# Retention rotary embedding: half-swap moved from permutation matmuls to SBUF-to-SBUF DMAs, sign folded into the sine table

A Trainium2 kernel in raw Bass, reviewed for correctness before it was run.

## The reference

~~~python
import jax, jax.numpy as jnp
from jax import lax
import numpy as np
D_MODEL = 1024
BATCH = 1
SEQ = 1024
DEPTH = 2
PLE_DIM = 256
RET_HEADS = 6
RET_HEAD_DIM = 64
RET_WIDTH = RET_HEADS * RET_HEAD_DIM
POOL_WINDOWS = (2, 4, 8, 16)
POOL_GROUPS = len(POOL_WINDOWS)
POOL_GROUP_DIM = 64
POOL_WIDTH = POOL_GROUPS * POOL_GROUP_DIM
MLSTM_HEADS = 4
MLSTM_HEAD_DIM = 96
MLSTM_WIDTH = MLSTM_HEADS * MLSTM_HEAD_DIM
MLSTM_CONV = 4
MIX_WIDTH = RET_WIDTH + POOL_WIDTH + MLSTM_WIDTH
IN_WIDTH = 4 * RET_WIDTH + POOL_WIDTH + 4 * MLSTM_WIDTH + 2 * MLSTM_HEADS
CHUNK = 128
D_FF = -(-8 * D_MODEL // (3 * 256)) * 256
ROPE_BASE = 10000.0
EPS = 1e-6
kernel_name = "hybrid_retention_pool_mlstm_block"
def rmsnorm(x, g):
    xf = x.astype(jnp.float32)
    y = xf * lax.rsqrt(jnp.mean(xf * xf, axis=-1, keepdims=True) + EPS)
    return (y * g.astype(jnp.float32)).astype(x.dtype)
def head_norm(h, g):
    b, s, nh, d = h.shape
    mu = jnp.mean(h, axis=-1, keepdims=True)
    hc = h - mu
    var = jnp.mean(hc * hc, axis=-1, keepdims=True)
    y = (hc * lax.rsqrt(var + EPS)).reshape(b, s, nh * d)
    return y * g.astype(jnp.float32)
def rope(x, pos):
    half = x.shape[-1] // 2
    inv = ROPE_BASE ** (-jnp.arange(half, dtype=jnp.float32) / half)
    ang = pos.astype(jnp.float32)[..., None] * inv
    cos = jnp.cos(ang)[:, :, None, :]
    sin = jnp.sin(ang)[:, :, None, :]
    x1, x2 = x[..., :half], x[..., half:]
    return jnp.concatenate([x1 * cos - x2 * sin, x1 * sin + x2 * cos], axis=-1)
def to_chunks(x):
    b, s, nh, d = x.shape
    return x.reshape(b, s // CHUNK, CHUNK, nh, d).transpose(0, 3, 1, 2, 4)
def from_chunks(y):
    b, nh, nc, c, d = y.shape
    return y.transpose(0, 2, 3, 1, 4).reshape(b, nc * c, nh, d)
def causal_conv(x, w, bias):
    k, c = w.shape
    y = lax.conv_general_dilated(
        x, w[:, None, :].astype(x.dtype), window_strides=(1,),
        padding=((k - 1, 0),), dimension_numbers=("NWC", "WIO", "NWC"),
        feature_group_count=c)
    return y + bias.astype(x.dtype)
def retention(q, k, v, g, pos, gn_gain):
    f32 = jnp.float32
    b, s, _ = q.shape
    nh, d = RET_HEADS, RET_HEAD_DIM
    qh = rope(q.reshape(b, s, nh, d).astype(f32), pos)
    kh = rope(k.reshape(b, s, nh, d).astype(f32), pos) * (d ** -0.5)
    vh = v.reshape(b, s, nh, d).astype(f32)
    log_gamma = jnp.log1p(-(2.0 ** (-5.0 - jnp.arange(nh, dtype=f32))))
    qc, kc, vc = to_chunks(qh), to_chunks(kh), to_chunks(vh)
    idx = jnp.arange(CHUNK, dtype=f32)
    rel = idx[:, None] - idx[None, :]
    decay = jnp.where(rel >= 0, jnp.exp(log_gamma[:, None, None] * jnp.maximum(rel, 0.0)), 0.0)
    scores = jnp.einsum('bhncd,bhnsd->bhncs', qc, kc) * decay[None, :, None]
    y_intra = jnp.einsum('bhncs,bhnse->bhnce', scores, vc)
    zeta = jnp.exp(log_gamma[:, None] * (CHUNK - 1 - idx))
    kv = jnp.einsum('bhncd,bhnce->bhnde', kc * zeta[None, :, None, :, None], vc)
    chunk_decay = jnp.exp(log_gamma * CHUNK)[None, :, None, None]
    def step(r, kv_n):
        return chunk_decay * r + kv_n, r
    _, r_prev = lax.scan(step, jnp.zeros((b, nh, d, d), f32), jnp.moveaxis(kv, 2, 0))
    r_prev = jnp.moveaxis(r_prev, 0, 2)
    xi = jnp.exp(log_gamma[:, None] * (idx + 1.0))
    y_cross = jnp.einsum('bhncd,bhnde->bhnce', qc, r_prev) * xi[None, :, None, :, None]
    y = head_norm(from_chunks(y_intra + y_cross), gn_gain)
    return (jax.nn.silu(g.astype(f32)) * y).astype(q.dtype)
def pool_mix(u, w_pool, pool_scale):
    f32 = jnp.float32
    b, s, _ = u.shape
    uf = u.astype(f32)
    csum = jnp.pad(lax.cumsum(uf, axis=1), ((0, 0), (1, 0), (0, 0)))
    t1 = jnp.arange(1, s + 1, dtype=f32)
    outs = []
    for gi, w in enumerate(POOL_WINDOWS):
        lo, hi = gi * POOL_GROUP_DIM, (gi + 1) * POOL_GROUP_DIM
        cs = csum[:, :, lo:hi]
        upper = cs[:, 1:]
        lower = jnp.pad(cs[:, :s + 1 - w], ((0, 0), (w - 1, 0), (0, 0)))
        count = jnp.minimum(t1, float(w))[None, :, None]
        outs.append((upper - lower) / count - uf[:, :, lo:hi])
    pooled = jnp.stack(outs, axis=2)
    mixed = jnp.einsum('bsgc,gcd->bsgd', pooled, w_pool.astype(f32)).reshape(b, s, POOL_WIDTH)
    return (mixed * pool_scale.astype(f32)).astype(u.dtype)
def mlstm(q, k, v, o, i_pre, f_pre, conv_w, conv_b, b_i, b_f, gn_gain):
    f32 = jnp.float32
    b, s, _ = q.shape
    nh, d = MLSTM_HEADS, MLSTM_HEAD_DIM
    qk = jax.nn.silu(causal_conv(jnp.concatenate([q, k], axis=-1).astype(f32), conv_w.astype(f32), conv_b))
    qh = qk[..., :MLSTM_WIDTH].reshape(b, s, nh, d) * (d ** -0.5)
    kh = qk[..., MLSTM_WIDTH:].reshape(b, s, nh, d)
    vh = v.reshape(b, s, nh, d).astype(f32)
    log_i = i_pre.astype(f32) + b_i.astype(f32)
    log_f = jax.nn.log_sigmoid(f_pre.astype(f32) + b_f.astype(f32))
    nc = s // CHUNK
    qc, kc, vc = to_chunks(qh), to_chunks(kh), to_chunks(vh)
    li = log_i.reshape(b, nc, CHUNK, nh).transpose(0, 3, 1, 2)
    lf = log_f.reshape(b, nc, CHUNK, nh).transpose(0, 3, 1, 2)
    bcum = lax.cumsum(lf, axis=3)
    b_last = bcum[..., -1]
    causal = jnp.tril(jnp.ones((CHUNK, CHUNK), dtype=bool))
    log_d = jnp.where(causal, bcum[..., :, None] - bcum[..., None, :] + li[..., None, :], -jnp.inf)
    log_w = b_last[..., None] - bcum + li
    a = jnp.max(log_w, axis=-1)
    kw = kc * jnp.exp(log_w - a[..., None])[..., None]
    kv_loc = jnp.einsum('bhncd,bhnce->bhnde', kw, vc)
    n_loc = jnp.sum(kw, axis=3)
    def step(carry, xs):
        c_st, n_st, m_st = carry
        kv_n, n_n, a_n, bl_n = xs
        m_new = jnp.maximum(bl_n + m_st, a_n)
        s_old = jnp.exp(bl_n + m_st - m_new)
        s_new = jnp.exp(a_n - m_new)
        c_new = s_old[..., None, None] * c_st + s_new[..., None, None] * kv_n
        n_new = s_old[..., None] * n_st + s_new[..., None] * n_n
        return (c_new, n_new, m_new), (c_st, n_st, m_st)
    init = (jnp.zeros((b, nh, d, d), f32), jnp.zeros((b, nh, d), f32), jnp.zeros((b, nh), f32))
    xs = (jnp.moveaxis(kv_loc, 2, 0), jnp.moveaxis(n_loc, 2, 0), jnp.moveaxis(a, 2, 0), jnp.moveaxis(b_last, 2, 0))
    _, (c_prev, n_prev, m_prev) = lax.scan(step, init, xs)
    c_prev = jnp.moveaxis(c_prev, 0, 2)
    n_prev = jnp.moveaxis(n_prev, 0, 2)
    m_prev = jnp.moveaxis(m_prev, 0, 2)
    log_inter = bcum + m_prev[..., None]
    m_row = jnp.maximum(log_inter, jnp.max(log_d, axis=-1))
    sc = jnp.einsum('bhncd,bhnsd->bhncs', qc, kc) * jnp.exp(log_d - m_row[..., None])
    inter = jnp.exp(log_inter - m_row)
    num = jnp.einsum('bhncs,bhnse->bhnce', sc, vc) + inter[..., None] * jnp.einsum('bhncd,bhnde->bhnce', qc, c_prev)
    den = jnp.sum(sc, axis=-1) + inter * jnp.einsum('bhncd,bhnd->bhnc', qc, n_prev)
    den = jnp.maximum(jnp.abs(den), jnp.exp(-m_row))
    h = head_norm(from_chunks(num / den[..., None]), gn_gain)
    return (jax.nn.sigmoid(o.astype(f32)) * h).astype(q.dtype)
def hybrid_layer(x, p_i, positions, norm_mix, w_in, ret_gn, pool_w, pool_scale,
                 conv_w, conv_b, b_igate, b_fgate, mlstm_gn, w_out, norm_ffn,
                 w_gate_up, w_down, norm_ple, w_ple_gate, w_ple_proj):
    h = rmsnorm(x, norm_mix)
    z = h @ w_in
    sizes = [RET_WIDTH] * 4 + [POOL_WIDTH] + [MLSTM_WIDTH] * 4 + [MLSTM_HEADS] * 2
    offs = np.cumsum(sizes)[:-1].tolist()
    (rq, rk, rv, rg, pu, mq, mk, mv, mo, mi, mf) = jnp.split(z, offs, axis=-1)
    y_ret = retention(rq, rk, rv, rg, positions, ret_gn)
    y_pool = pool_mix(pu, pool_w, pool_scale)
    y_ml = mlstm(mq, mk, mv, mo, mi, mf, conv_w, conv_b, b_igate, b_fgate, mlstm_gn)
    x = x + jnp.concatenate([y_ret, y_pool, y_ml], axis=-1) @ w_out
    h = rmsnorm(x, norm_ffn)
    gu = h @ w_gate_up
    x = x + (jax.nn.silu(gu[..., :D_FF]) * gu[..., D_FF:]) @ w_down
    hp = rmsnorm(x, norm_ple)
    x = x + jax.nn.sigmoid(hp @ w_ple_gate) * (p_i @ w_ple_proj)
    return x
def setup_inputs(seed: int = 0) -> dict:
    key = jax.random.key(seed)
    ks = jax.random.split(key, 24)
    f32 = jnp.float32
    def nrm(k, shape, scale):
        return jax.random.normal(k, shape, f32) * scale
    def gain(k, shape):
        return 1.0 + 0.05 * jax.random.normal(k, shape, f32)
    return {
        "x": nrm(ks[0], (BATCH, SEQ, D_MODEL), 1.0),
        "p": nrm(ks[1], (DEPTH, BATCH, SEQ, PLE_DIM), 1.0),
        "positions": jnp.broadcast_to(jnp.arange(SEQ, dtype=jnp.int32), (BATCH, SEQ)),
        "norm_mix": gain(ks[2], (DEPTH, D_MODEL)),
        "w_in": nrm(ks[3], (DEPTH, D_MODEL, IN_WIDTH), D_MODEL ** -0.5),
        "ret_gn": gain(ks[4], (DEPTH, RET_WIDTH)),
        "pool_w": nrm(ks[5], (DEPTH, POOL_GROUPS, POOL_GROUP_DIM, POOL_GROUP_DIM), POOL_GROUP_DIM ** -0.5),
        "pool_scale": gain(ks[6], (DEPTH, POOL_WIDTH)),
        "conv_w": nrm(ks[7], (DEPTH, MLSTM_CONV, 2 * MLSTM_WIDTH), MLSTM_CONV ** -0.5),
        "conv_b": nrm(ks[8], (DEPTH, 2 * MLSTM_WIDTH), 0.02),
        "b_igate": nrm(ks[9], (DEPTH, MLSTM_HEADS), 0.1),
        "b_fgate": jnp.broadcast_to(jnp.linspace(3.0, 6.0, MLSTM_HEADS, dtype=f32), (DEPTH, MLSTM_HEADS)) + nrm(ks[10], (DEPTH, MLSTM_HEADS), 0.1),
        "mlstm_gn": gain(ks[11], (DEPTH, MLSTM_WIDTH)),
        "w_out": nrm(ks[12], (DEPTH, MIX_WIDTH, D_MODEL), MIX_WIDTH ** -0.5),
        "norm_ffn": gain(ks[13], (DEPTH, D_MODEL)),
        "w_gate_up": nrm(ks[14], (DEPTH, D_MODEL, 2 * D_FF), D_MODEL ** -0.5),
        "w_down": nrm(ks[15], (DEPTH, D_FF, D_MODEL), D_FF ** -0.5),
        "norm_ple": gain(ks[16], (DEPTH, D_MODEL)),
        "w_ple_gate": nrm(ks[17], (DEPTH, D_MODEL, D_MODEL), D_MODEL ** -0.5),
        "w_ple_proj": nrm(ks[18], (DEPTH, PLE_DIM, D_MODEL), PLE_DIM ** -0.5),
        "norm_final": gain(ks[19], (D_MODEL,)),
    }
def reference(x, p, positions, norm_mix, w_in, ret_gn, pool_w, pool_scale,
              conv_w, conv_b, b_igate, b_fgate, mlstm_gn, w_out, norm_ffn,
              w_gate_up, w_down, norm_ple, w_ple_gate, w_ple_proj, norm_final):
    for i in range(DEPTH):
        x = hybrid_layer(x, p[i], positions, norm_mix[i], w_in[i], ret_gn[i],
                         pool_w[i], pool_scale[i], conv_w[i], conv_b[i],
                         b_igate[i], b_fgate[i], mlstm_gn[i], w_out[i],
                         norm_ffn[i], w_gate_up[i], w_down[i], norm_ple[i],
                         w_ple_gate[i], w_ple_proj[i])
    return rmsnorm(x, norm_final)
_drawn_inputs = setup_inputs
def setup_inputs(seed=0):
    import zlib
    import numpy as np
    out = dict(_drawn_inputs(seed))
    spreads = {}
    factors = {'conv_b': 4.099,
     'b_igate': 200.0,
     'mlstm_gn': 2.725,
     'norm_ple': 5.67,
     'ret_gn': 3.118,
     'pool_scale': 2.94}
    for name, (base, spread) in spreads.items():
        noise = np.random.default_rng([zlib.crc32(name.encode()), seed]).standard_normal(out[name].shape)
        drawn = base * np.exp(spread * noise) if base else spread * noise
        out[name] = __import__('jax').numpy.asarray(drawn.astype(out[name].dtype))
    for name, factor in factors.items():
        out[name] = (out[name] * factor).astype(out[name].dtype)
    return out
~~~

## The kernel before

This version passed the check below.

Parts that the change does not touch are left out, as marked.

~~~python
from contextlib import ExitStack
import numpy as np
import concourse.bass as bass
from concourse import mybir
F32 = mybir.dt.float32
F32R = mybir.dt.float32r
I32 = mybir.dt.int32
ACT = mybir.ActivationFunctionType
ALU = mybir.AluOpType
AX = mybir.AxisListType
P = 128
D = 1024
S = 1024
HALF = 512
DEPTH = 2
KC = D // P
PLE = 256
RH, RD = 6, 64
RW = RH * RD
PAIRS = RW // P
PW = 256
MH, MD = 4, 96
MW = MH * MD
MC = MW // P
CONV = 4
CHUNK = 128
NCH = S // CHUNK
DFF = 2816
FT = DFF // P
EPS = 1e-6
MSCALE = float(MD) ** -0.5
RSCALE = float(RD) ** -0.5
NSTD = 2
NBS = FT - NSTD
PARTS = [range(0, 8), range(8, 14), range(14, 22)]
U_GATES, U_MQ, U_MK, U_MV, U_MO, U_RG, U_POOL, U_RET, U_OUT, U_FFN = 0, 1, 4, 7, 10, 13, 16, 18, 27, 35
U_DN = U_FFN + 2 * NSTD
U_PROJ = U_DN + 8 * len(PARTS)
U_GATE = U_PROJ + 2
UNITS = U_GATE + 8
RING = 3
PRODUCTS = 7 * NBS
M_A11, M_A12, M_S2, M_S1, M_S3, M_S4, M_A22 = range(7)
BLOCKS = [(0, 0, 0, 96), (1, 0, 96, 128), (1, 1, 0, 64), (2, 1, 64, 128), (2, 2, 0, 32), (3, 2, 32, 128)]
MIX_ORDER = [5, 6, 7, 3, 4, 0, 1, 2]
EARLY = MIX_ORDER[:-1]
C_ID, C_ONE, C_PERM, C_CEN, C_MEAN, C_NEG = [i * P for i in range(6)]
C_DEC = 6 * P
C_XI = C_DEC + RH * P
C_ZETA = C_XI + PAIRS * P
C_GAM = C_ZETA + RH
C_INVC = C_GAM + PAIRS
C_INVW = C_INVC + 2 * 16
C_PART = C_INVW + 2
C_ALL = C_PART + 1
A_FFN, A_PLE, A_NEXT = 0, 8, 16
A_CW = 24
A_CB = A_CW + 6 * CONV
A_GB = A_CB + 6
A_RG = A_GB + 1
A_PS = A_RG + PAIRS
A_MG = A_PS + 2
A_PW = A_MG + MC
A_ALL = A_PW + 2 * P
def macro_schedule():
    m = [("norm",)] + [("unit", u) for u in range(U_MO)] + [("half", U_MO, 0), ("ml_cols",), ("half", U_MO, 1)]
# ... lines 67 to 86 left out
MACRO = macro_schedule()
# ... lines 88 to 92 left out
    return divmod(u - U_DN, 8)
def columns(u):
    return P * len(PARTS[part_of(u)[0]]) if U_DN <= u < U_PROJ else 1024
FILL0 = [sum(unit_fills(v) for v in range(u)) for u in range(UNITS + 1)]
FILLS = FILL0[UNITS]
FILLS_TOLD = FILLS - UNITS
STAGE_FILLS = {
    "ml_cols": lambda *a: [(("tt", b), b) for b in range(4)],
    "ml_a": lambda n: [(("tk", n), 0), (("tv", n), 1), (("ms", n), 3)],
    "ml_b": lambda n: [(("num", n), 0), (("int", n), 1)] + ([(("kv", n), 2)] if n < NCH - 1 else []),
    "ml_fin": lambda *a: [(("yt", j, h), (2 * j + h) % 4) for j in range(MC) for h in range(2)],
    "pool": lambda *a: [(("pm", j, h), 2 * j + h) for j in range(2) for h in range(2)],
    "rope": lambda p: [(("pk", p, 0), 0), (("pk", p, 1), 1), (("pq", p, 0), 2), (("pq", p, 1), 3)],
    "turn": lambda p: [(("kz", p, 0), 0), (("kz", p, 1), 1), (("vt", p, 0), 2), (("vt", p, 1), 3)],
    "scores": lambda p: [(("rs", p, e, h), 2 * e + h) for h in range(2) for e in range(2)],
    "state": lambda p: [(("rkv", p), 0)],
    "ret_y": lambda p: [(("ry", p, h), 1 + h) for h in range(2)],
    "spread": lambda p: [(("rv", p, 0), 3), (("rv", p, 1), 0)],
}
NORMS = {"norm": 0, "ffn": 1, "ple_proj": 2}
def norm_fills(i):
    return [(("sum", i, 0), 0), (("sum", i, 1), 1), (("row", i, 0), 2), (("row", i, 1), 3)]
def plan_aux():
    table, order, per_bank = {}, 0, [0] * 4
    for item in MACRO:
        if item[0] in NORMS:
            fills = norm_fills(NORMS[item[0]])
        elif item[0] in STAGE_FILLS:
            fills = STAGE_FILLS[item[0]](*item[1:])
        else:
            continue
        for name, bank in fills:
            table[name] = (bank, order, per_bank[bank])
            order += 1
            per_bank[bank] += 1
    return table, order, per_bank
AUX, AUX_FILLS, AUX_PER_BANK = plan_aux()
VEC_STEPS = 283
OUT_LAST = [m for m in range(4, KC)] + [m for m in range(4)]
FFN_PIECES = [(c, h) for c in range(KC) for h in range(2) if h == 0 or c % 2] + [(c, 1) for c in range(0, KC, 2)]
PLE_PIECES = [(c, h) for c in range(4, KC) for h in range(2)] + [(c, h) for h in range(2) for c in range(4)]
def plan_weights():
    loads, occupant, took, raw_before = [], [None] * 6, {}, {}
    at, unit_turn, block_turn, last_in = 0, 0, 0, [None] * 4
    landed, taken = {}, [0] * 4
    def load(key, slot):
        loads.append((key, slot))
        raw_before[key] = last_in[slot]
        last_in[slot] = key
        taken[slot] += 1
# ... lines 143 to 161 left out
LOADS, TOOK, RAW_BEFORE, LANDED = plan_weights()
ROW_OF = {key: t for t, (key, _) in enumerate(LOADS)}
# ... lines 164 to 170 left out
def build(nc, w_d, x_d, p_d, pos_d, const_d, par_d, early_d, out_d):
    spill_d = nc.dram_tensor("x_spill", (P, KC, S), F32, kind="Internal").ap()
    rows_d = nc.dram_tensor("rows_spill", (MH, S + NCH), F32, kind="Internal").ap()
    act_d = nc.dram_tensor("act_spill", (P, FT, S), F32, kind="Internal").ap()
    turns_d = nc.dram_tensor("turns_spill", (P, 2, S), F32, kind="Internal").ap()
    with ExitStack() as ctx:
        def sb(name, shape, dt=F32):
            return ctx.enter_context(nc.sbuf_tensor(name, shape, dt))[:]
        def sem(name):
            return ctx.enter_context(nc.semaphore(name))
        XB = 4 * KC * S
        WB = 30720
# ... lines 183 to 243 left out
        proj = ctx.enter_context(nc.psum_tensor("proj", [P, 4, HALF], F32))
        aux = ctx.enter_context(nc.psum_tensor("aux", [P, 4, HALF], F32))
# ... lines 246 to 284 left out
        act_stored = Signal(sem("act_stored"), 16 * FT)
        act_landed = [Signal(sem(f"act_landed{i}"), 32 if i < 4 else 16) for i in range(7)]
        act_hi_made = Signal(sem("act_hi_made"), FT)
        act_ready = Signal(sem("act_ready"), FT)
        turns_kept, turns_back = sem("turns_kept"), sem("turns_back")
        h_hi = Signal(sem("h_hi_made"), 64)
        h_ready = Signal(sem("h_ready"), 64)
        silu_made = Signal(sem("qk_ready"), 2 * MH)
        heads_moved = [Signal(sem(f"heads_moved{i}"), 96) for i in range(2)]
        rows_kept, ends_spread = Signal(sem("rows_kept"), 32), Signal(sem("ends_spread"), 16 * MH)
        d_rows = Signal(sem("d_rows_landed"), 16 * MH * NCH)
        d_log = Signal(sem("d_log_made"), NCH)
        row_act = Signal(sem("row_funcs"), 5)
        d_exp = Signal(sem("d_exp"), NCH)
        gated = Signal(sem("gate_funcs"), 6)
        rc_sig = Signal(sem("token_rstd"), 6)
        ml_rt = Signal(sem("ml_root"), 1)
        ret_rstd = Signal(sem("ret_rstd"), 2 * PAIRS)
        ret_sq = Signal(sem("ret_squares"), 2 * PAIRS)
        p_hi_made = Signal(sem("p_hi_made"), 2)
        p_ready = Signal(sem("p_ready"), 2)
        ple_sig = Signal(sem("ple_sigmoid"), 16)
        trig_spread = sem("trig_spread")
        result = sem("result")
        x_ple = Signal(sem("x_ple"), 16)
# ... lines 310 to 320 left out
        def filled_at(L, u, k):
            if k == unit_fills(u) - 1:
                return unit_done.at(L, u + 1)
            return fill_done.at(L, FILL0[u] - u + k + 1)
        def emptied_at(L, u, k):
            return emptied[bank(u, k)].at(L, (FILL0[u] + k) // 4 + 1)
        def free_at(L, u, k):
            return emptied[bank(u, k)].at(L, (FILL0[u] + k) // 4)
        def aux_at(L, name):
            return aux_done.at(L, AUX[name][1] + 1)
        def aux_read(name):
            return aux_emptied[AUX[name][0]].sem
        def aux_read_at(L, name):
            return aux_emptied[AUX[name][0]].at(L, AUX[name][2] + 1)
        def aux_free_at(L, name):
            return aux_emptied[AUX[name][0]].at(L, AUX[name][2])
        def mark_at(L, name):
# ... lines 338 to 396 left out
        def _(v):
# ... lines 398 to 607 left out
            def ml_b(L, n):
                E = MD + 1
# ... lines 610 to 656 left out
            def ml_fin(L):
                v.wait_ge(gated.sem, gated.at(L, 3))
                for j in range(MC):
                    for h in range(2):
                        name = ("yt", j, h)
                        v.wait_ge(aux_done.sem, aux_at(L, name))
                        o = mix[:, 5 + j, hs(h)]
                        v.scalar_tensor_tensor(o, abank(name), par[:, A_MG + j:A_MG + j + 1], o, ALU.mult,
                                               ALU.mult).then_inc(aux_read(name), 1)
            def shifted_add(L, dst, src, sh, r):
                v.tensor_copy(dst[r, 0:sh], src[r, 0:sh]).then_inc(vec_step.sem, 1)
                count()
                v.tensor_tensor(dst[r, sh:], src[r, sh:], src[r, 0:S - sh], ALU.add).then_inc(vec_step.sem, 1)
                v.wait_ge(vec_step.sem, step_at(L))
            def pool_sums(L):
                every, low, high = slice(0, P), slice(0, 64), slice(64, P)
                for j in range(2):
                    v.wait_ge(emptied[bank(U_POOL + j, 0)].sem, emptied_at(L, U_POOL + j, 0))
                    v.wait_ge(emptied[bank(U_POOL + j, 1)].sem, emptied_at(L, U_POOL + j, 1))
                    u, a, b = mix[:, 3 + j, :], pool_t[:, 0, :], pool_t[:, 1, :]
                    shifted_add(L, a, u, 1, every)
# ... lines 678 to 689 left out
                    v.tensor_tensor(tmp16[:, :], win[:, 0:16],
                                    const[:, C_INVC + 16 * j:C_INVC + 16 * j + 16], ALU.mult).then_inc(vec_step.sem, 1)
                    v.wait_ge(vec_step.sem, step_at(L))
                    v.tensor_tensor(tmp16[:, :], tmp16[:, :], u[:, 0:16], ALU.subtract).then_inc(vec_step.sem, 1)
                    v.wait_ge(vec_step.sem, step_at(L))
                    v.scalar_tensor_tensor(u, win, const[:, C_INVW + j:C_INVW + j + 1], u, ALU.mult,
                                           ALU.subtract).then_inc(vec_step.sem, 1)
                    v.wait_ge(vec_step.sem, step_at(L))
                    v.tensor_copy(u[:, 0:16], tmp16[:, :]).then_inc(vec_step.sem, 1)
                    v.wait_ge(vec_step.sem, step_at(L, ("pooled", j)))
            T0, QR, KR, QX, VT, KZ, SC0 = rw
            def rope(L, p):
                b = p % 2
                if p == 0:
                    v.wait_ge(trig_spread, 64)
                    if L > 0:
                        v.wait_ge(turns_back, 16)
                for which, name, dst in ((1, "pk", KR), (0, "pq", QR)):
                    u = U_RET + 3 * p + which
                    v.wait_ge(emptied[bank(u, 0)].sem, emptied_at(L, u, 0))
                    v.wait_ge(emptied[bank(u, 1)].sem, emptied_at(L, u, 1))
                    v.tensor_tensor(T0[:, :], rqkv[:, b, which, :], cosT[:, :], ALU.mult).then_inc(vec_step.sem, 1)
                    v.wait_ge(vec_step.sem, step_at(L, ("cos_part", p, which)))
                    for h in range(2):
                        v.wait_ge(aux_done.sem, aux_at(L, (name, p, h)))
                        v.tensor_tensor(dst[:, hs(h)], abank((name, p, h)), sinT[:, hs(h)],
                                        ALU.mult).then_inc(aux_emptied[AUX[(name, p, h)][0]].sem, 1)
                    for h in range(2):
                        v.wait_ge(aux_read((name, p, h)), aux_read_at(L, (name, p, h)))
                        v.tensor_tensor(dst[:, hs(h)], dst[:, hs(h)], T0[:, hs(h)], ALU.add).then_inc(vec_step.sem, 1)
                        v.wait_ge(vec_step.sem, step_at(L, ("roped", p, which, h)))
            def turn(L, p):
                for h in range(2):
                    name = ("kz", p, h)
                    v.wait_ge(aux_done.sem, aux_at(L, name))
                    src = abank(name).rearrange("p (n e d) -> p n e d", n=4, e=2)
                    dst = KZ[:, hs(h)].rearrange("p (n e d) -> p n e d", n=4, e=2)
                    for e in range(2):
                        ins = v.tensor_scalar(dst[:, :, e, :], src[:, :, e, :],
                                              const[:, C_ZETA + 2 * p + e:C_ZETA + 2 * p + e + 1], None, ALU.mult)
                        if e == 0:
                            ins.then_inc(vec_step.sem, 1)
# ... lines 732 to 734 left out
            def scores(L, p):
# ... lines 736 to 739 left out
                for h in range(2):
                    for e in range(2):
                        dst = SC0.rearrange("p (n c) -> p n c", c=P) if e == 0 else sc1[:, :, :]
                        dec = const[:, C_DEC + P * (2 * p + e):C_DEC + P * (2 * p + e) + P].unsqueeze(1).to_broadcast([P, 4, P])
                        name = ("rs", p, e, h)
                        v.wait_ge(aux_done.sem, aux_at(L, name))
                        v.tensor_tensor(dst[:, 4 * h:4 * h + 4, :], abank(name).rearrange("p (n c) -> p n c", c=P),
                                        dec, ALU.mult).then_inc(aux_read(name), 1)
            def state(L, p):
                v.memset(rst[:, 0, :], 0.0).then_inc(vec_step.sem, 1)
                v.wait_ge(vec_step.sem, step_at(L))
                v.wait_ge(aux_done.sem, aux_at(L, ("rkv", p)))
                kvp = abank(("rkv", p)).rearrange("p (n d) -> p n d", n=NCH)
                for n in range(NCH - 1):
# ... lines 754 to 758 left out
                    else:
                        ins.then_inc(aux_emptied[0].sem, 1)
            def spread(L, p):
                for h in range(2):
                    name = ("rv", p, h)
                    v.wait_ge(aux_read(("ry", p, h)), aux_read_at(L, ("ry", p, h)))
                    v.wait_ge(ret_rstd.sem, ret_rstd.at(L, 2 * p + h + 1))
                    v.scalar_tensor_tensor(T0[:, hs(h)], T0[:, hs(h)], par[:, A_RG + p:A_RG + p + 1],
                                           KZ[:, hs(h)], ALU.mult, ALU.mult).then_inc(vec_step.sem, 1)
                    v.wait_ge(vec_step.sem, step_at(L))
                    v.wait_ge(gated.sem, gated.at(L, 4 + p))
                    v.tensor_tensor(mix[:, p, hs(h)], mix[:, p, hs(h)], T0[:, hs(h)], ALU.mult).then_inc(vec_step.sem, 1)
                    v.wait_ge(vec_step.sem, step_at(L, ("ret_mix", p, h)))
            def mix_low(L, k, c, h):
# ... lines 773 to 1026 left out
        def _(a):
# ... lines 1028 to 1114 left out
            def ffn_down(L):
# ... lines 1116 to 1135 left out
                for j in range(16):
                    n, h = divmod(j, 2)
                    square(L, 16, j, lambda c, h, j: a.wait_ge(emptied[bank(U_DN + 16 + j // 2, h)].sem,
                                                               emptied_at(L, U_DN + 16 + j // 2, h)), OUT_LAST)
                    if n < 4:
# ... lines 1141 to 1145 left out
            for c in range(KC):
                a.dma_start(x[:, c, :], x_d[:, c, :]).then_inc(x_landed[c], 16)
            a.dma_start(const[:, :], const_d).then_inc(const_landed, 16)
            a.sem_inc(h_hi.sem, 16)
            a.sem_inc(sq_made.sem, 16)
            a.wait_ge(early_landed, 16)
            for c in range(KC):
                a.wait_ge(x_landed[c], 16)
                a.activation(hh[:, c, :], x[:, c, :], ACT.Copy, scale=mix_gain[:, c:c + 1]).then_inc(first_hi, 1)
                a.activation(mix[:, c, :], x[:, c, :], ACT.Square).then_inc(first_sq, 1)
            T0, QR, KR, QX, VT, KZ, SC0 = rw
            by = "p (n c) -> p n c"
            for L in range(DEPTH):
                a.wait_ge(gains_kept, L + 1)
                a.dma_start(par[:, :], par_d[L]).then_inc(par_landed, 16)
                kept_d = x_d if L == 0 else spill_d
                if L > 0:
                    a.dma_start(spill_d, x[:, :, :]).then_inc(spilled, 16)
                for item in MACRO:
                    what, args = item[0], item[1:]
                    if what == "norm":
                        if L > 0:
                            a.wait_ge(unit_done.sem, unit_done.at(L, 0))
                        for j in range(16 if L > 0 else 0):
                            h, c = divmod(j, 8)
# ... lines 1171 to 1178 left out
                    elif what == "unit":
# ... lines 1180 to 1194 left out
                        if u == U_MV + 1:
# ... lines 1196 to 1200 left out
                            a.activation(rows[96:96 + MH, 0, :], mix[0:MH, 4, :], ACT.Exp,
                                         scale=-1.0).then_inc(row_act.sem, 1)
                            a.wait_ge(vec_step.sem, mark_at(L, "pw_log"))
                            a.activation(rows[0:MH, 1, :], mix[0:MH, 3, :], ACT.Exp).then_inc(row_act.sem, 1)
                        if u == U_MV + 2:
                            for i in range(2 * MH):
                                for c in range(MC * (i // MH), MC * (i // MH) + min(i % MH, MC - 1) + 1):
                                    a.wait_ge(heads_moved[c % 2].sem, moved_at(L, c))
                                a.activation(qk[0:MD, i, :], qk[0:MD, i, :], ACT.Silu).then_inc(silu_made.sem, 1)
                            a.wait_ge(rows_kept.sem, rows_kept.at(L, 16))
                            for h in range(MH):
                                a.dma_start(dmat[:, h, :], rows_d[h, 0:P].partition_broadcast(P)).then_inc(d_rows.sem, 16)
                            a.wait_ge(vec_step.sem, mark_at(L, "rows_end"))
                            a.dma_start(rows_d[:, S:S + NCH], rows[32:32 + MH, 1, 0:NCH]).then_inc(rows_kept.sem, 16)
                            a.wait_ge(rows_kept.sem, rows_kept.at(L, 32))
                            for h in range(MH):
                                a.dma_start(so4[:, h, :], rows_d[h, S:S + NCH].partition_broadcast(P)).then_inc(ends_spread.sem, 16)
                            for i, table in enumerate((sinT, cosT) if L == 0 else ()):
                                a.wait_ge(trig_step, 9 + 7 * i)
                                for h in range(2):
                                    r = slice(64 * h, 64 * h + 64)
                                    a.activation(table[r, hs(h)], ang[r, 1 + i, :], ACT.Sin).then_inc(pre_act, 1)
                            for i, table in enumerate((sinT, cosT) if L == 0 else ()):
                                a.wait_ge(pre_act, 2 * i + 2)
                                for h in range(2):
                                    a.dma_start(table[64 - 64 * h:128 - 64 * h, hs(h)],
                                                table[64 * h:64 * h + 64, hs(h)]).then_inc(trig_spread, 16)
                    elif what == "ml_cols":
                        for b in range(4):
                            a.wait_ge(aux_done.sem, aux_at(L, ("tt", b)))
                            src = abank(("tt", b)).rearrange("p (n q h) -> p n q h", n=2, q=8)
                            a.activation(tt[:, 2 * b:2 * b + 2, :, :], src[:, :, 0:5, 0:MH],
                                         ACT.Copy).then_inc(aux_emptied[b].sem, 1)
                    elif what == "ml_a":
                        n = args[0]
                        a.wait_ge(aux_done.sem, aux_at(L, ("tv", n)))
                        if n == 0:
                            a.wait_ge(vec_step.sem, mark_at(L, "vx_ones"))
                        a.activation(vx[:, n % 2, :, 0:MD], abank(("tv", n))[:, 0:MW].rearrange("p (h d) -> p h d", h=MH),
                                     ACT.Copy).then_inc(aux_emptied[1].sem, 1)
                        a.wait_ge(d_log.sem, d_log.at(L, n + 1))
                        a.activation(dmat.rearrange("p h c -> p (h c)"), dmat.rearrange("p h c -> p (h c)"),
                                     ACT.Exp).then_inc(d_exp.sem, 1)
                        if n < NCH - 1:
                            a.wait_ge(aux_read(("ms", n)), aux_read_at(L, ("ms", n)))
                            for h in range(MH):
                                a.dma_start(dmat[:, h, :], rows_d[h, P * (n + 1):P * (n + 2)].partition_broadcast(P)).then_inc(d_rows.sem, 16)
                    elif what == "gate_funcs":
                        if L == 0:
                            a.wait_ge(trig_spread, 64)
                            a.dma_start(turns_d, turns[:, :, :]).then_inc(turns_kept, 16)
                        for i, c in enumerate((5, 6, 7, 0, 1, 2)):
                            u = U_MO + i
                            a.wait_ge(emptied[bank(u, 0)].sem, emptied_at(L, u, 0))
                            a.wait_ge(emptied[bank(u, 1)].sem, emptied_at(L, u, 1))
                            a.activation(mix[:, c, :], mix[:, c, :], ACT.Sigmoid if i < 3 else ACT.Silu).then_inc(gated.sem, 1)
                        a.wait_ge(vec_step.sem, mark_at(L, ("ml_var", NCH - 1)))
                        a.activation(stat[:, :, :], stat[:, :, :], ACT.Sqrt, bias=eps_c,
                                     scale=1.0 / MD).then_inc(ml_rt.sem, 1)
                    elif what == "pool":
                        for j in range(2):
                            for h in range(2):
                                name = ("pm", j, h)
                                a.wait_ge(aux_done.sem, aux_at(L, name))
                                a.activation(mix[:, 3 + j, hs(h)], abank(name), ACT.Copy,
                                             scale=par[:, A_PS + j:A_PS + j + 1]).then_inc(aux_read(name), 1)
                    elif what == "turn":
                        p = args[0]
                        for h in range(2):
                            name = ("vt", p, h)
                            a.wait_ge(aux_done.sem, aux_at(L, name))
                            a.activation(VT[:, hs(h)], abank(name), ACT.Copy).then_inc(aux_read(name), 1)
                        if p == PAIRS - 1:
                            a.wait_ge(vec_step.sem, mark_at(L, ("cos_part", p, 0)))
                            a.dma_start(x[:, 0:3, :], kept_d[:, 0:3, :]).then_inc(reloaded[1], 16)
                    elif what == "ret_y":
                        p = args[0]
                        for h in range(2):
                            name = ("ry", p, h)
                            a.wait_ge(aux_done.sem, aux_at(L, name))
                            a.activation(KR[:, hs(h)], abank(name), ACT.Square).then_inc(ret_sq.sem, 1)
                            a.activation(T0[:, hs(h)], abank(name), ACT.Copy).then_inc(aux_read(name), 1)
                        if p == PAIRS - 1:
                            a.dma_start(x[:, 6:8, :], kept_d[:, 6:8, :]).then_inc(reloaded[2], 16)
                    elif what == "spread":
                        p = args[0]
                        for h in range(2):
                            name = ("rv", p, h)
                            a.wait_ge(aux_done.sem, aux_at(L, name))
                            a.activation(KZ[:, hs(h)], abank(name), ACT.Ln, bias=eps_c).then_inc(aux_read(name), 1)
                            a.wait_ge(aux_read(name), aux_read_at(L, name))
                            a.activation(KZ[:, hs(h)], KZ[:, hs(h)], ACT.Exp, scale=-0.5).then_inc(ret_rstd.sem, 1)
                    elif what == "early_high":
                        a.dma_start(x[:, 3:6, :], kept_d[:, 3:6, :]).then_inc(reloaded[0], 16)
                        a.wait_ge(unit_done.sem, unit_done.at(L, U_OUT))
                        for i in range(14):
# ... lines 1297 to 1299 left out
                            elif c < 5:
                                a.wait_ge(aux_read(("pm", c - 3, h)), aux_read_at(L, ("pm", c - 3, h)))
                            else:
                                a.wait_ge(aux_read(("yt", c - 5, h)), aux_read_at(L, ("yt", c - 5, h)))
                            a.activation(hh[:, c, hs(h)], mix[:, c, hs(h)], ACT.Copy).then_inc(h_hi.sem, 1)
                    elif what == "mix_split":
# ... lines 1306 to 1309 left out
                    elif what == "out_units":
                        a.wait_ge(h_ready.sem, h_ready.at(L, 32))
                        for j in range(16):
                            c, h = divmod(j, 2)
                            square(L, 0, j, lambda c, h, j: a.wait_ge(emptied[bank(U_OUT + c, h)].sem,
                                                                      emptied_at(L, U_OUT + c, h)))
                            if h == 0 or c % 2:
# ... lines 1317 to 1319 left out
                        for j in range(4):
                            a.activation(sum_whole(2, j), x[:, 2 * j, hs(1)], ACT.Copy,
                                         scale=gain(2 * j)).then_inc(made_b12.sem, 1)
                        roots(L, 1)
                        rows_out(L, 1)
# ... lines 1325 to 1443 left out
        def _(pe):
# ... lines 1445 to 1587 left out
            for L in range(DEPTH):
                for item in MACRO:
# ... lines 1590 to 1613 left out
                    elif what == "ml_a":
# ... lines 1615 to 1628 left out
                        ins.then_inc(aux_done.sem, 1)
                        pe.wait_ge(aux_read(("ms", n)), aux_free_at(L, ("ms", n)))
                        for h in range(MH):
                            ins = pe.matmul(abank(("ms", n))[:, P * h:P * h + P], qk[0:MD, MH + h, cs], qk[0:MD, h, cs],
                                            start=True, stop=True)
                        ins.then_inc(aux_done.sem, 1)
                    elif what == "ml_b":
                        n = args[0]
                        cs, E = slice(P * n, P * n + P), MD + 1
                        pe.wait_ge(aux_read(("ms", n)), aux_read_at(L, ("ms", n)))
                        pe.wait_ge(aux_read(("tv", n)), aux_read_at(L, ("tv", n)))
                        pe.wait_ge(aux_read(("num", n)), aux_free_at(L, ("num", n)))
                        for h in range(MH):
                            ins = pe.matmul(abank(("num", n))[:, E * h:E * h + E], smat[:, h, :], vx[:, n % 2, h, :],
                                            start=True, stop=True)
                        ins.then_inc(aux_done.sem, 1)
                        if n > 0:
                            pe.wait_ge(aux_read(("kv", n - 1)), aux_read_at(L, ("kv", n - 1)))
                        else:
                            pe.wait_ge(vec_step.sem, mark_at(L, "c_zero"))
                        pe.wait_ge(aux_read(("int", n)), aux_free_at(L, ("int", n)))
                        for h in range(MH):
                            ins = pe.matmul(abank(("int", n))[:, E * h:E * h + E], qk[0:MD, h, cs], cst[0:MD, n % 2, h, :],
                                            start=True, stop=True)
                        ins.then_inc(aux_done.sem, 1)
                        if n < NCH - 1:
                            pe.wait_ge(aux_read(("tk", n)), aux_read_at(L, ("tk", n)))
                            pe.wait_ge(aux_read(("kv", n)), aux_free_at(L, ("kv", n)))
                            for h in range(MH):
                                ins = pe.matmul(abank(("kv", n))[0:MD, E * h:E * h + E], kw[:, h, :],
                                                vx[:, n % 2, h, :], start=True, stop=True)
                            ins.then_inc(aux_done.sem, 1)
                    elif what == "ml_fin":
                        for j in range(MC):
                            for h in range(2):
                                name = ("yt", j, h)
                                pe.wait_ge(vec_step.sem, mark_at(L, ("ml_y", 4 * h + 3)))
                                pe.wait_ge(aux_read(name), aux_free_at(L, name))
                                for n in range(4):
                                    ins = pe.transpose(abank(name)[:, P * n:P * n + P], vm[:, 4 * h + n, P * j:P * j + P], ident)
                                ins.then_inc(aux_done.sem, 1)
                    elif what == "pool":
                        for j in range(2):
                            pe.wait_ge(vec_step.sem, mark_at(L, ("pooled", j)))
                            for h in range(2):
                                name = ("pm", j, h)
                                pe.wait_ge(aux_read(name), aux_free_at(L, name))
                                pe.matmul(abank(name), par[:, A_PW + P * j:A_PW + P * j + P],
                                                   mix[:, 3 + j, hs(h)], start=True, stop=True).then_inc(aux_done.sem, 1)
                    elif what == "rope":
                        p = args[0]
                        for w, nm in ((1, "pk"), (0, "pq")):
                            for h in range(2):
                                pe.wait_ge(emptied[bank(U_RET + 3 * p + w, h)].sem, emptied_at(L, U_RET + 3 * p + w, h))
                                pe.wait_ge(aux_read((nm, p, h)), aux_free_at(L, (nm, p, h)))
                                pe.matmul(abank((nm, p, h)), const[:, C_PERM:C_PERM + P],
                                                   rqkv[:, p % 2, w, hs(h)], start=True, stop=True).then_inc(aux_done.sem, 1)
                    elif what == "turn":
                        p = args[0]
                        for h in range(2):
                            name = ("kz", p, h)
                            pe.wait_ge(vec_step.sem, mark_at(L, ("roped", p, 1, h)))
                            pe.wait_ge(aux_read(name), aux_free_at(L, name))
                            for n in range(4):
                                o = HALF * h + P * n
                                ins = pe.transpose(abank(name)[:, P * n:P * n + P], KR[:, o:o + P], ident)
                            ins.then_inc(aux_done.sem, 1)
                        for h in range(2):
                            name = ("vt", p, h)
                            pe.wait_ge(emptied[bank(U_RET + 3 * p + 2, h)].sem, emptied_at(L, U_RET + 3 * p + 2, h))
                            pe.wait_ge(aux_read(name), aux_free_at(L, name))
                            for n in range(4):
                                o = HALF * h + P * n
# ... lines 1702 to 1704 left out
                    elif what == "scores":
                        p = args[0]
                        pe.wait_ge(vec_step.sem, mark_at(L, ("roped", p, 0, 1)))
                        for h in range(2):
                            for e in range(2):
                                pe.wait_ge(aux_read(("rs", p, e, h)), aux_free_at(L, ("rs", p, e, h)))
                            for n in range(4):
                                o = HALF * h + P * n
# ... lines 1713 to 1718 left out
                    elif what == "state":
                        p = args[0]
                        name = ("rkv", p)
                        pe.wait_ge(aux_read(("vt", p, 1)), aux_read_at(L, ("vt", p, 1)))
                        pe.wait_ge(aux_read(("kz", p, 1)), aux_read_at(L, ("kz", p, 1)))
                        pe.wait_ge(aux_read(name), aux_free_at(L, name))
                        for n in range(NCH):
                            for e in range(2):
# ... lines 1727 to 1806 left out
                    elif what == "ple_gate":
                        for m in range(8):
                            for h in range(2):
                                ready = None
                                if m == 0:
                                    ready = lambda i, k, h=h: pe.wait_ge(h_ready.sem, h_ready.at(L, 48 + PLE_PIECES.index((k, h)) + 1))
                                narrow(L, U_GATE + m, h, ready=ready)
            sums(DEPTH, -16, 0)
            spread_rstd(DEPTH, 0)
def constants():
    c = np.zeros((P, C_ALL), np.float64)
    i = np.arange(P)
    c[:, C_ID:C_ID + P] = np.eye(P)
    c[:, C_ONE:C_ONE + P] = 1.0
    for m in range(P):
        if m % RD < RD // 2:
            c[m + RD // 2, C_PERM + m] = -1.0
        else:
            c[m - RD // 2, C_PERM + m] = 1.0
    same = (i[:, None] // RD == i[None, :] // RD) / float(RD)
    c[:, C_CEN:C_CEN + P] = np.eye(P) - same
    c[:, C_MEAN:C_MEAN + P] = same
    c[:, C_NEG:C_NEG + P] = np.where(i[:, None] <= i[None, :], 0.0, -1e30)
    gamma = 1.0 - 2.0 ** (-5.0 - np.arange(RH))
    for h in range(RH):
        rel = i[None, :] - i[:, None]
        c[:, C_DEC + P * h:C_DEC + P * h + P] = np.where(rel >= 0, RSCALE * gamma[h] ** np.maximum(rel, 0), 0.0)
        c[:, C_ZETA + h] = RSCALE * gamma[h] ** (CHUNK - 1 - i)
    for p in range(PAIRS):
        g = gamma[2 * p + i // RD]
        c[:, C_XI + P * p:C_XI + P * p + P] = g[:, None] ** (i[None, :] + 1)
# ... lines 1838 to 1885 left out
def kernel(x, p, positions, norm_mix, w_in, ret_gn, pool_w, pool_scale, conv_w, conv_b, b_igate, b_fgate,
# ... lines 1887 to 1920 left out
    args = [nc.dram_tensor(n, a.shape, mybir.dt.from_np(a.dtype), kind="ExternalInput").ap() for n, a in arrays.items()]
    out = nc.dram_tensor("out", (P, KC, S), F32, kind="ExternalOutput").ap()
# ... lines 1923 to 1927 left out
~~~

## The change

The rotary step of the retention heads needs each head's two 32-row halves exchanged. The old kernel did this with a signed permutation matmul on TensorE and read the result from PSUM. The new one has the ScalarE queue copy the halves by DMA into `QX` and `SC0`, which are idle at that point, and puts the minus sign into `sinT` through a per-partition scale column. This removes twelve fp32 matmuls and their PSUM fills per layer, and starts the exchange of the next pair as soon as the present pair's output matmuls are done.

~~~diff
--- before.py
+++ after.py
@@ -43,16 +43,17 @@
 M_A11, M_A12, M_S2, M_S1, M_S3, M_S4, M_A22 = range(7)
 BLOCKS = [(0, 0, 0, 96), (1, 0, 96, 128), (1, 1, 0, 64), (2, 1, 64, 128), (2, 2, 0, 32), (3, 2, 32, 128)]
 MIX_ORDER = [5, 6, 7, 3, 4, 0, 1, 2]
 EARLY = MIX_ORDER[:-1]
-C_ID, C_ONE, C_PERM, C_CEN, C_MEAN, C_NEG = [i * P for i in range(6)]
-C_DEC = 6 * P
+C_ID, C_ONE, C_CEN, C_MEAN, C_NEG = [i * P for i in range(5)]
+C_DEC = 5 * P
 C_XI = C_DEC + RH * P
 C_ZETA = C_XI + PAIRS * P
 C_GAM = C_ZETA + RH
 C_INVC = C_GAM + PAIRS
 C_INVW = C_INVC + 2 * 16
-C_PART = C_INVW + 2
+C_SIGN = C_INVW + 2
+C_PART = C_SIGN + 1
 C_ALL = C_PART + 1
 A_FFN, A_PLE, A_NEXT = 0, 8, 16
 A_CW = 24
 A_CB = A_CW + 6 * CONV
@@ -101,9 +102,8 @@
     "ml_a": lambda n: [(("tk", n), 0), (("tv", n), 1), (("ms", n), 3)],
     "ml_b": lambda n: [(("num", n), 0), (("int", n), 1)] + ([(("kv", n), 2)] if n < NCH - 1 else []),
     "ml_fin": lambda *a: [(("yt", j, h), (2 * j + h) % 4) for j in range(MC) for h in range(2)],
     "pool": lambda *a: [(("pm", j, h), 2 * j + h) for j in range(2) for h in range(2)],
-    "rope": lambda p: [(("pk", p, 0), 0), (("pk", p, 1), 1), (("pq", p, 0), 2), (("pq", p, 1), 3)],
     "turn": lambda p: [(("kz", p, 0), 0), (("kz", p, 1), 1), (("vt", p, 0), 2), (("vt", p, 1), 3)],
     "scores": lambda p: [(("rs", p, e, h), 2 * e + h) for h in range(2) for e in range(2)],
     "state": lambda p: [(("rkv", p), 0)],
     "ret_y": lambda p: [(("ry", p, h), 1 + h) for h in range(2)],
@@ -126,9 +126,9 @@
             order += 1
             per_bank[bank] += 1
     return table, order, per_bank
 AUX, AUX_FILLS, AUX_PER_BANK = plan_aux()
-VEC_STEPS = 283
+VEC_STEPS = 289
 OUT_LAST = [m for m in range(4, KC)] + [m for m in range(4)]
 FFN_PIECES = [(c, h) for c in range(KC) for h in range(2) if h == 0 or c % 2] + [(c, 1) for c in range(0, KC, 2)]
 PLE_PIECES = [(c, h) for c in range(4, KC) for h in range(2)] + [(c, h) for h in range(2) for c in range(4)]
 def plan_weights():
@@ -293,8 +293,9 @@
         heads_moved = [Signal(sem(f"heads_moved{i}"), 96) for i in range(2)]
         rows_kept, ends_spread = Signal(sem("rows_kept"), 32), Signal(sem("ends_spread"), 16 * MH)
         d_rows = Signal(sem("d_rows_landed"), 16 * MH * NCH)
         d_log = Signal(sem("d_log_made"), NCH)
+        swapped = [Signal(sem(f"{n}_swapped"), 64 * PAIRS) for n in "qk"]
         row_act = Signal(sem("row_funcs"), 5)
         d_exp = Signal(sem("d_exp"), NCH)
         gated = Signal(sem("gate_funcs"), 6)
         rc_sig = Signal(sem("token_rstd"), 6)
@@ -703,21 +704,16 @@
                 if p == 0:
                     v.wait_ge(trig_spread, 64)
                     if L > 0:
                         v.wait_ge(turns_back, 16)
-                for which, name, dst in ((1, "pk", KR), (0, "pq", QR)):
-                    u = U_RET + 3 * p + which
-                    v.wait_ge(emptied[bank(u, 0)].sem, emptied_at(L, u, 0))
-                    v.wait_ge(emptied[bank(u, 1)].sem, emptied_at(L, u, 1))
+                for which, other, dst in ((1, QX, KR), (0, SC0, QR)):
                     v.tensor_tensor(T0[:, :], rqkv[:, b, which, :], cosT[:, :], ALU.mult).then_inc(vec_step.sem, 1)
                     v.wait_ge(vec_step.sem, step_at(L, ("cos_part", p, which)))
+                    v.wait_ge(swapped[which].sem, swapped[which].at(L, 64 * p + 64))
+                    v.tensor_tensor(other[:, :], other[:, :], sinT[:, :], ALU.mult).then_inc(vec_step.sem, 1)
+                    v.wait_ge(vec_step.sem, step_at(L))
                     for h in range(2):
-                        v.wait_ge(aux_done.sem, aux_at(L, (name, p, h)))
-                        v.tensor_tensor(dst[:, hs(h)], abank((name, p, h)), sinT[:, hs(h)],
-                                        ALU.mult).then_inc(aux_emptied[AUX[(name, p, h)][0]].sem, 1)
-                    for h in range(2):
-                        v.wait_ge(aux_read((name, p, h)), aux_read_at(L, (name, p, h)))
-                        v.tensor_tensor(dst[:, hs(h)], dst[:, hs(h)], T0[:, hs(h)], ALU.add).then_inc(vec_step.sem, 1)
+                        v.tensor_tensor(dst[:, hs(h)], other[:, hs(h)], T0[:, hs(h)], ALU.add).then_inc(vec_step.sem, 1)
                         v.wait_ge(vec_step.sem, step_at(L, ("roped", p, which, h)))
             def turn(L, p):
                 for h in range(2):
                     name = ("kz", p, h)
@@ -1154,8 +1150,16 @@
                 a.activation(hh[:, c, :], x[:, c, :], ACT.Copy, scale=mix_gain[:, c:c + 1]).then_inc(first_hi, 1)
                 a.activation(mix[:, c, :], x[:, c, :], ACT.Square).then_inc(first_sq, 1)
             T0, QR, KR, QX, VT, KZ, SC0 = rw
             by = "p (n c) -> p n c"
+            def swap_halves(L, p):
+                for which, to in ((1, QX), (0, SC0)):
+                    u = U_RET + 3 * p + which
+                    for h in range(2):
+                        a.wait_ge(emptied[bank(u, h)].sem, emptied_at(L, u, h))
+                    for r in range(0, P, 32):
+                        o = r ^ 32
+                        a.dma_start(to[o:o + 32, :], rqkv[r:r + 32, p % 2, which, :]).then_inc(swapped[which].sem, 16)
             for L in range(DEPTH):
                 a.wait_ge(gains_kept, L + 1)
                 a.dma_start(par[:, :], par_d[L]).then_inc(par_landed, 16)
                 kept_d = x_d if L == 0 else spill_d
@@ -1218,9 +1222,10 @@
                             for i, table in enumerate((sinT, cosT) if L == 0 else ()):
                                 a.wait_ge(trig_step, 9 + 7 * i)
                                 for h in range(2):
                                     r = slice(64 * h, 64 * h + 64)
-                                    a.activation(table[r, hs(h)], ang[r, 1 + i, :], ACT.Sin).then_inc(pre_act, 1)
+                                    a.activation(table[r, hs(h)], ang[r, 1 + i, :], ACT.Sin,
+                                                 scale=const[r, C_SIGN:C_SIGN + 1] if i == 0 else 1.0).then_inc(pre_act, 1)
                             for i, table in enumerate((sinT, cosT) if L == 0 else ()):
                                 a.wait_ge(pre_act, 2 * i + 2)
                                 for h in range(2):
                                     a.dma_start(table[64 - 64 * h:128 - 64 * h, hs(h)],
@@ -1257,8 +1262,9 @@
                         a.wait_ge(vec_step.sem, mark_at(L, ("ml_var", NCH - 1)))
                         a.activation(stat[:, :, :], stat[:, :, :], ACT.Sqrt, bias=eps_c,
                                      scale=1.0 / MD).then_inc(ml_rt.sem, 1)
                     elif what == "pool":
+                        swap_halves(L, 0)
                         for j in range(2):
                             for h in range(2):
                                 name = ("pm", j, h)
                                 a.wait_ge(aux_done.sem, aux_at(L, name))
@@ -1279,8 +1285,10 @@
                             name = ("ry", p, h)
                             a.wait_ge(aux_done.sem, aux_at(L, name))
                             a.activation(KR[:, hs(h)], abank(name), ACT.Square).then_inc(ret_sq.sem, 1)
                             a.activation(T0[:, hs(h)], abank(name), ACT.Copy).then_inc(aux_read(name), 1)
+                        if p < PAIRS - 1:
+                            swap_halves(L, p + 1)
                         if p == PAIRS - 1:
                             a.dma_start(x[:, 6:8, :], kept_d[:, 6:8, :]).then_inc(reloaded[2], 16)
                     elif what == "spread":
                         p = args[0]
@@ -1674,16 +1682,8 @@
                                 name = ("pm", j, h)
                                 pe.wait_ge(aux_read(name), aux_free_at(L, name))
                                 pe.matmul(abank(name), par[:, A_PW + P * j:A_PW + P * j + P],
                                                    mix[:, 3 + j, hs(h)], start=True, stop=True).then_inc(aux_done.sem, 1)
-                    elif what == "rope":
-                        p = args[0]
-                        for w, nm in ((1, "pk"), (0, "pq")):
-                            for h in range(2):
-                                pe.wait_ge(emptied[bank(U_RET + 3 * p + w, h)].sem, emptied_at(L, U_RET + 3 * p + w, h))
-                                pe.wait_ge(aux_read((nm, p, h)), aux_free_at(L, (nm, p, h)))
-                                pe.matmul(abank((nm, p, h)), const[:, C_PERM:C_PERM + P],
-                                                   rqkv[:, p % 2, w, hs(h)], start=True, stop=True).then_inc(aux_done.sem, 1)
                     elif what == "turn":
                         p = args[0]
                         for h in range(2):
                             name = ("kz", p, h)
@@ -1817,13 +1817,9 @@
     c = np.zeros((P, C_ALL), np.float64)
     i = np.arange(P)
     c[:, C_ID:C_ID + P] = np.eye(P)
     c[:, C_ONE:C_ONE + P] = 1.0
-    for m in range(P):
-        if m % RD < RD // 2:
-            c[m + RD // 2, C_PERM + m] = -1.0
-        else:
-            c[m - RD // 2, C_PERM + m] = 1.0
+    c[:, C_SIGN] = np.where(i % RD < RD // 2, -1.0, 1.0)
     same = (i[:, None] // RD == i[None, :] // RD) / float(RD)
     c[:, C_CEN:C_CEN + P] = np.eye(P) - same
     c[:, C_MEAN:C_MEAN + P] = same
     c[:, C_NEG:C_NEG + P] = np.where(i[:, None] <= i[None, :], 0.0, -1e30)
~~~

## The check

The check is the build for the chip, then a run in the instruction-level simulator with its race detector on. The run must end, and the outputs must be finite and agree with the reference within bounds. The ways it can end:

A. it passes
B. a data race: two accesses to the same memory (SBUF, PSUM or DRAM) that nothing orders, a PSUM bank conflict among them
C. a semaphore race: a wait that different increments can meet, or an increment or clear that is not ordered with a wait and can change what the wait sees
D. deadlock or hang: instructions wait on each other for ever, whether the build finds the cycle, the simulator stops, or the run times out
E. NaN or inf turns up in an output or on the way
F. wrong values: finite, but they differ from the reference by more than the check allows
G. a read of memory that was never written or still holds another tile's data, or an access out of bounds
H. the build refuses the kernel: no space, an operand or instruction that the hardware rules do not allow, or a check of the builder such as low-precision accumulation
I. the chip stops the program with an error

## The review, before the run

**Numerics and layout: safe.** The old `C_PERM` gave `-x[m+32]` for the first half and `x[m-32]` for the second. The new code sends rows `r` to `o = r ^ 32` (0↔32, 64↔96). `C_SIGN` is -1 where `i % 64 < 32`, and sin(-a) = -sin(a). The `trig_spread` copies shift by 64 rows, which keeps the sign. The layer-1 restore through `turns_d` holds the signed table.

**Counts: safe.** Each `which` has four vector steps instead of three, so 2 × 3 pairs gives +6 and 283 becomes 289. Each swap is 4 DMAs × 16 = 64, so 192 per layer matches `64 * PAIRS`. The wait `64 * p + 64` needs all four DMAs. Pair p+1 is issued only after pair p was consumed, so no foreign increment can meet the wait. The aux tables are rebuilt from `STAGE_FILLS` without the rope fills.

**`QX`/`SC0` for pairs 1 and 2: safe.** `swap_halves(L, p + 1)` follows ACT's wait on `aux_done` for `("ry", p, 1)`, so PE has finished reading both. Vector rewrites them in `scores` only after its own swap wait and `roped` waits.

**`KR` after losing the `pk` wait: safe.** `spread(p)` waits on `ret_rstd`, which follows the `rv` matmuls that read `KR`.

**`C_SIGN` read by ACT:** probably ordered through `trig_step`.

**Removed `emptied` waits in `rope`: doubtful.** The first product reads `rqkv[:, b, 1, :]` before the wait on `swapped[1]`. If VectorE writes `rqkv` itself, a later `vec_step` wait in `pool_sums` or `spread` probably covers it. The MACRO order is not shown.

**Swap for pair 0 at `pool`: doubtful.** Before, the first writes to `QX` and `SC0` came from vector in `scores`. Now a DMA writes them as soon as units `U_RET` and `U_RET + 1` are emptied. If either shares bytes with `pool_t` or `vm`, nothing visible orders the two.

**Source buffer of the swap: least trusted.** The DMAs are new readers of `rqkv`. In `turn(2)` ACT does `a.wait_ge(vec_step.sem, mark_at(L, ("cos_part", p, 0)))` and then `a.dma_start(x[:, 0:3, :], kept_d[:, 0:3, :])`.

The wait on the last read of `rqkv` q, and the size of three S-rows, say that `x[:, 0:3]` is `rqkv[:, 0]`. Pair 2 uses that slot, since 2 % 2 = 0.

In the old kernel this wait was enough. Vector had read q, and the `pq` matmuls came before the `vt` transposes on PE, whose `aux_done` ACT had also waited for.

In the new kernel the q rows of pair 2 are also read by the four `swapped[0]` DMAs issued in `ret_y(1)`. Only vector waits for them, at 192·L + 192. That wait stands after the step marked `("cos_part", 2, 0)`.

- `cos_part(2, 0)` is signalled before vector waits on `swapped[0]`.
- `vt` on PE follows `kz`, which waits for `("roped", 2, 1, h)`. That covers `swapped[1]` (k) only.
- PE first needs `("roped", 2, 0, 1)` in `scores`. The explicit `cos_part` wait suggests that stage comes after `turn`.

So, as far as the printed lines show, the reload can write `rqkv[:, 0, 0, :]` with no semaphore path from the q-swap reads. Both DMAs sit on the ACT queue, but the Trainium skill's page "DMA: Bandwidth & Descriptors" says a shared queue does not order dependent DMAs and only the completion semaphore does. By time the swap would usually finish first, so the values would probably be right while the detector reports the pair. An ACT wait on `swapped[0]` before the reload would close it.

**Deadlock:** ACT now waits for pair p+1's units inside `ret_y(p)`. This is fine if those units precede `spread(p)`, which the double buffer makes likely.

**Build:** there are two more semaphores and no new SBUF. The 32-row DMAs start on 32-row boundaries, and the [64, 1] scale matches its partitions.

Chances: A 0.20, B 0.64, C 0.02, D 0.06, E 0.01, F 0.04, G 0.01, H 0.02, I 0.00.

Forecast: B.

## The result

The version failed with a data race.

~~~text
RaceCondition: Single-core race (core 0)
READ(ret_qkv_70) without proper synchronization with prior op WRITE(ret_qkv_70) which is DVE instruction #338, but this READ is only synchronized with DVE instructions through #337.
Prior Instruction I-805 : DVE TensorTensor wait:S[fill_done]>=20 out=[dt.float32@ret_qkv_70_set+1024:[[6144, 128], [1, 512]]] in=[dt.float32@proj_set+1024:[[2048, 128], [1, 512]], dt.float32@rstd_set:[[1024, 128], [1, 512]]] op=AluOpType.mult  update:S[proj_emptied2]++1
Current Instruction I-813 : DVE TensorTensor wait:S[trig_spread]>=64 out=[dt.float32@ret_t0_73_set:[[1024, 128], [1, 1024]]] in=[dt.float32@ret_qkv_70_set+1024:[[6144, 128], [1, 1024]], dt.float32@turns_set:[[2048, 128], [1, 1024]]] op=AluOpType.mult  update:S[vec_step]++1
  Fil
~~~

## The repair

A later version passed the same check. Against the failing version:

~~~diff
--- before.py
+++ after.py
@@ -700,18 +700,21 @@
                     v.wait_ge(vec_step.sem, step_at(L, ("pooled", j)))
             T0, QR, KR, QX, VT, KZ, SC0 = rw
             def rope(L, p):
                 b = p % 2
                 if p == 0:
                     v.wait_ge(trig_spread, 64)
                     if L > 0:
                         v.wait_ge(turns_back, 16)
                 for which, other, dst in ((1, QX, KR), (0, SC0, QR)):
+                    u = U_RET + 3 * p + which
+                    v.wait_ge(emptied[bank(u, 0)].sem, emptied_at(L, u, 0))
+                    v.wait_ge(emptied[bank(u, 1)].sem, emptied_at(L, u, 1))
                     v.tensor_tensor(T0[:, :], rqkv[:, b, which, :], cosT[:, :], ALU.mult).then_inc(vec_step.sem, 1)
                     v.wait_ge(vec_step.sem, step_at(L, ("cos_part", p, which)))
                     v.wait_ge(swapped[which].sem, swapped[which].at(L, 64 * p + 64))
                     v.tensor_tensor(other[:, :], other[:, :], sinT[:, :], ALU.mult).then_inc(vec_step.sem, 1)
                     v.wait_ge(vec_step.sem, step_at(L))
                     for h in range(2):
                         v.tensor_tensor(dst[:, hs(h)], other[:, hs(h)], T0[:, hs(h)], ALU.add).then_inc(vec_step.sem, 1)
                         v.wait_ge(vec_step.sem, step_at(L, ("roped", p, which, h)))
             def turn(L, p):
~~~

## Why

The fault is the deletion of three lines at the head of the loop in `rope`: `u = U_RET + 3 * p + which` and the two waits on `emptied[bank(u, 0)].sem` and `emptied[bank(u, 1)].sem`. They stood before the product `v.tensor_tensor(T0[:, :], rqkv[:, b, which, :], cosT[:, :], ALU.mult)`. That product reads data which VectorE itself wrote earlier, when it emptied the projection banks.

The message can be placed by arithmetic.

- **The read.** It carries `wait:S[trig_spread]>=64`, so it is the first product of `rope` with p = 0. `which` is then 1.
- **The address.** The row step of `ret_qkv` is 6144 = 2 × 3 × 1024, and offset 1024 is slot 0, `which` 1. The read covers 1024 columns there, and the write covers the first 512, which is half 0 of unit `U_RET + 1` = 19.
- **The write.** It waits `fill_done>=20`. With two fills in each earlier unit, `FILL0[19]` is 38 and `FILL0[u] - u + k + 1` is 38 − 19 + 0 + 1 = 20. Fill 38 falls on bank 38 mod 4 = 2, which agrees with `proj_set+1024` and `proj_emptied2`. This is layer 0, if `at(0, n)` is n.

The write is DVE instruction #338 and it increments `proj_emptied2`, not `vec_step`. The old `rope` waited for that semaphore to reach 11: 38 // 4 + 1 = 10, plus a start of 1. After the change nothing VectorE waits for before the product stands for the completion of #338, and the tool finds order only through #337.

Two new waits look as if they could replace the lost ones, and neither does. `swap_halves` waits on the same `emptied` semaphores, but in ACT's stream, so by itself it orders the DMA reads and not VectorE's read. VectorE inherits that order through `swapped[which]`, but that wait stands after the cosine product.

The second trip of the loop (`which` 0) is probably covered, because VectorE has by then waited on `swapped[1]` and the tool counts order as a prefix of DVE instructions. That is an inference; the run stopped at the first trip.

The repair puts the three lines back and changes nothing else. The wait is on the increment that the writing instruction itself carries, so it cures the race and does not merely silence the report. The lines for `which` 1 are the ones the message calls for. Those for `which` 0 may be redundant. No run separates them.

The repaired version keeps the DMAs, `C_SIGN`, the step count of 289, the reuse of `QX` and `SC0`, and the reload in `turn`, and it passes the check.

Not settled: which earlier wait gives order through #337, how many DVE instructions lie between write and read, and whether p = 1 and p = 2 would have raced as well. These depend on lines left out.

## On a chip

Harm is possible but not shown. The Trainium skill's page "VectorE: DVE Perf Modes" says that program order on VectorE does not make a read after write safe and reports stale reads between consecutive instructions, but also that one intervening DVE instruction removed them. The number of DVE instructions between #338 and the read is not printed, so whether stale k values would appear is open.

## The review in hindsight

The letter was right and the pair was wrong. The review did reach the faulty read, in its paragraph on the removed `emptied` waits, and noted that the first product comes before the wait on `swapped[1]`. It marked the matter doubtful but leaned towards safe: "a later `vec_step` wait in `pool_sums` or `spread` probably covers it." That assumed such a wait comes after the write of k for pair 0. The `MACRO` order was not there to prove it, but `rope` itself gave the warning. The deleted lines were the only waits for that write ahead of the product in `rope`. `pool_sums` still has waits of the same kind, for its own units, before VectorE reads `mix[:, 3 + j, :]`, and no new wait stands ahead of the product.

Most of the weight went to the reload `a.dma_start(x[:, 0:3, :], kept_d[:, 0:3, :])` against the q swap of pair 2. The repaired version leaves that reload and its waits unchanged and passes, so the check does not object to it. The regions or stage order may differ from what was supposed, a wait in the lines left out may order the two, or the tool may order the two DMAs; the evidence does not say which, and the pass does not prove the pair safe on a chip.

## What to carry to other kernels

When a change moves work off one engine and deletes waits with it, list for each deleted wait every later access it protected, including accesses of the engine that did the waiting. A wait moved into another engine's stream protects the first engine only from the point where that engine waits for the result. On VectorE a read of its own earlier write needs a wait or an explicit drain too, and one placed after the read does not count.
